# A change to a kernel

A Trainium2 kernel in raw Bass. Each change is traced through the code before it is run; then its result is given, and at the end why.

## The inputs

From the reference program:

~~~python
D_MODEL = 1024
BATCH = 1
SEQ = 256
DEPTH = 2
PLE_DIM = 256
N_EVEN = (DEPTH + 1) // 2
N_ODD = DEPTH // 2
D_FF = 2816
NORM_EPS = 1e-6
LN_EPS = 1e-5
GM_CHUNK = 128
GM_HEADS = 8
GM_HEAD_DIM = 128
GM_WIDTH = GM_HEADS * GM_HEAD_DIM
SSD_HEAD_DIM = 64
SSD_HEADS = 16
SSD_INNER = SSD_HEADS * SSD_HEAD_DIM
SSD_GROUPS = 2
SSD_STATE = 128
SSD_CONV = 4
SSD_CHUNK = 128
SSD_CONV_CH = SSD_INNER + 2 * SSD_GROUPS * SSD_STATE
HYB_IN = 2 * GM_WIDTH + SSD_INNER + SSD_CONV_CH + SSD_HEADS
HYB_OUT = GM_WIDTH + SSD_INNER
MLA_HEADS = 16
MLA_NOPE = 128
MLA_ROPE = 64
MLA_V = 128
MLA_Q_LORA = 256
MLA_KV_LORA = 128
MLA_QK = MLA_NOPE + MLA_ROPE
MLA_IN = MLA_Q_LORA + MLA_KV_LORA + MLA_ROPE
ROPE_BASE = 10000.0
ATTN_BLOCK = 128
kernel_name = "hybrid_gmlp_ssd_mla_macaron"
~~~

The reference program's inputs, by name, type and shape:

~~~text
x: float32 [1, 256, 1024]
p: float32 [2, 1, 256, 256]
positions: int32 [1, 256]
ffn1_pre_g: float32 [2, 1024]
ffn1_w_in: float32 [2, 1024, 5632]
ffn1_w_down: float32 [2, 2816, 1024]
ffn1_post_g: float32 [2, 1024]
mix_pre_g: float32 [2, 1024]
mix_post_g: float32 [2, 1024]
ffn2_pre_g: float32 [2, 1024]
ffn2_w_in: float32 [2, 1024, 5632]
ffn2_w_down: float32 [2, 2816, 1024]
ffn2_post_g: float32 [2, 1024]
ple_pre_g: float32 [2, 1024]
ple_w_gate: float32 [2, 1024, 1024]
ple_w_proj: float32 [2, 256, 1024]
ple_post_g: float32 [2, 1024]
hyb_w_in: float32 [1, 1024, 4624]
gm_ln_g: float32 [1, 1024]
gm_ln_b: float32 [1, 1024]
gm_w_s: float32 [1, 8, 128, 128]
gm_b_s: float32 [1, 8, 128]
ssd_conv_w: float32 [1, 4, 1536]
ssd_conv_b: float32 [1, 1536]
ssd_dt_bias: float32 [1, 16]
ssd_a_log: float32 [1, 16]
ssd_d: float32 [1, 16]
ssd_norm_g: float32 [1, 1024]
hyb_w_out: float32 [1, 2048, 1024]
mla_w_in: float32 [1, 1024, 448]
mla_q_norm_g: float32 [1, 256]
mla_kv_norm_g: float32 [1, 128]
mla_w_uq: float32 [1, 256, 3072]
mla_w_ukv: float32 [1, 128, 4096]
mla_w_out: float32 [1, 2048, 1024]
~~~

## The kernel

This version passes the check below. Parts that the changes do not touch are left out, as marked.

~~~python
from contextlib import ExitStack
import numpy as np
import concourse.bass as bass
from concourse import mybir
D = 1024
SEQ = 256
P = 128
D_FF = 2816
PLE = 256
BANK = 512
UNIT = 2048
RING = 5
KT = D // P
# ... lines 14 to 21 left out
NOPE, ROPE, VD = 128, 64, 128
# ... lines 23 to 28 left out
def hybrid_trunk(nc, stages, a, out):
# ... lines 30 to 34 left out
    for s, (kind, _) in enumerate(stages):
# ... lines 36 to 39 left out
    with ctx:
# ... lines 41 to 48 left out
        raw = place("raw", [P, RING, UNIT])
        WL = place("WL", [P, RING, UNIT], f32r, offset=base)
        WH = place("WH", [P, RING, UNIT], f32r)
        x_at = at[0]
        X = place("X", [P, KT, 2, SEQ], f32r)
        XH, XL = X[:, :, 0, :], X[:, :, 1, :]
# ... lines 55 to 62 left out
        junk = place("junk", [P, D])
# ... lines 64 to 66 left out
        qg_cols = place("qg_cols", [P, KT], offset=c_at + 8192)
# ... lines 68 to 73 left out
        zeros = place("zeros", [P, BANK], bf16, offset=s_at)
# ... lines 75 to 89 left out
        PS = ctx.enter_context(nc.psum_tensor("PS", [P, 8, BANK], f32))
# ... lines 91 to 93 left out
        sems = {}
        def sem(name):
# ... lines 96 to 102 stand in the diff
                     "dve_chain", "pool_chain", "stored"):
            sem(name)
# ... lines 105 to 109 left out
        def load_unit(sp, n):
            if n >= RING:
                sp.wait_ge(sem("w_used"), n - RING + 1)
            sp.dma_start(raw[:, n % RING, :], a["stream"][n, :, :]).then_inc(sem(f"raw{n % RING}"), 16)
        def split_hi(act, n):
            if n >= n_units:
                return
            act.wait_ge(sem(f"raw{n % RING}"), 16 * (n // RING + (1 if n % RING > 1 else 0)))
            act.activation(WH[:, n % RING, :], raw[:, n % RING, :], ACT.Copy).then_inc(sem("w_hi"), 1)
        def split_lo(dve, n):
            if n >= n_units:
                return
            dve.wait_ge(sem("w_hi"), n - 1)
            dve.tensor_tensor(WL[:, n % RING, :], raw[:, n % RING, :], WH[:, n % RING, :],
                              ALU.subtract).then_inc(sem("w_lo"), 1)
        def splitter(eng, split):
            done = [0]
            def split_to(n):
                while done[0] <= n:
                    split(eng, done[0])
                    done[0] += 1
            return done, split_to
        def whole(tile, n):
            return tile[:, n % RING, :]
        def product(pe, out_ap, xh, xl, wh, wl, start, stop):
            pe.matmul(out_ap, xh, wh, start=start, stop=False)
            pe.matmul(out_ap, xl, wh, start=False, stop=False)
            return pe.matmul(out_ap, xh, wl, start=False, stop=stop)
        def tok(t):
            return slice(t * P, (t + 1) * P)
        def split_done(pe, n):
            pe.wait_ge(sem("w_lo"), n + 1)
# ... lines 142 to 150 left out
        def wide(pe, n, t, bank, xh, xl, kt, start, stop, done=None, middle=None):
            split_done(pe, n)
            wh = whole(WH, n).rearrange("p (k n) -> p k n", k=2)
            wl = whole(WL, n).rearrange("p (k n) -> p k n", k=2)
            for c in range(2):
# ... lines 156 to 161 left out
                if (t, c) == (1, 1):
                    ins.then_inc(sem("w_used"), 1)
                elif done:
                    ins.then_inc(sem(done), 1)
        def col(s, t, what):
            c = (2 * s + t) * 8 + what
            return stat[:, c:c + 1]
        SQ, RS = 0, 1
        POST_RS, POST_SQ, POST_EPS = 2, 3, 5
        def post_factor(s):
            return 0.5 if stages[s][0] == "ffn" else 1.0
        def half(a_):
            return slice(a_ * BANK, (a_ + 1) * BANK)
        def source(s, t, b):
            n = 2 * t + b
            if stages[s][0] == "ple":
                return gsb[:, t, half(b)], sem("ple_done"), 4 * sum(k == "ple" for k, _ in stages[:s]) + n + 1
# ... lines 179 to 203 stand in the diff
            else:
                for b in range(2):
                    eng.wait_ge(sem(f"x_in{t}{b}"), 16)
        def pre_square(act, s, t):
            h_ready(act, s, t)
            if t:
                act.wait_ge(sem("pre_sq"), 2 * s + 1)
                if stages[s][0] == "mla":
                    act.wait_ge(sem("ml_sq"), 1)
            elif s:
                act.wait_ge(sem("post_sq"), 4 * s)
            act.activation(junk[:, :], h[:, t, :], ACT.Square, scale=1.0 / 32, accum_out=col(s, t, SQ))\
               .then_inc(sem("pre_sq"), 1)
        def inverse_rms(pool, s, t):
            pool.wait_ge(sem("pre_sq"), 2 * s + t + 1)
# ... lines 219 to 223 left out
        def gained(dve, s, t, b):
            src, ready, value = source(s, t, b)
            dve.wait_ge(ready, value)
            if stages[s][0] != "ple":
                dve.wait_ge(sem("post_sq"), 4 * s + 2 * t + b + 1)
            if (t, b) == (0, 0):
                dve.wait_ge(sem("pg"), 16 * (s + 1))
            dve.tensor_tensor(hn[:, t, half(b)], src, PG[:, half(b)], ALU.mult).then_inc(sem("post_y"), 1)
        def post_mean(dve, s, t):
            dve.wait_ge(sem("post_sq"), 4 * s + 2 * t + 2)
            if stages[s][0] == "ffn":
                dve.wait_ge(sem("pre_rs"), 2 * s + t + 1)
            dve.tensor_scalar(col(s, t, POST_RS), col(s, t, POST_SQ), col(s, t, POST_SQ + 1),
                              col(s, t, POST_EPS) if stages[s][0] == "ffn" else EPS, ALU.add, ALU.add)\
               .then_inc(sem("post_ms"), 1)
# ... lines 239 to 246 left out
        def behind(dve, s, t, between=None):
            for b in range(2):
                if stages[s][0] == "ple":
                    ple_product(dve, s, t, b)
                gained(dve, s, t, b)
# ... lines 252 to 257 stand in the diff
                if s + 1 < NS:
                    normed(dve, s + 1, t, b)
        def normed(dve, s, t, b):
            h_ready(dve, s, t, b)
            if (t, b) == (0, 0):
                dve.wait_ge(sem("qg"), 16 * s)
            dve.tensor_tensor(hn[:, t, half(b)], h[:, t, half(b)], QG[:, half(b)], ALU.mult)\
               .then_inc(sem("hn_done"), 1)
        def x_bank(s, t, a_):
# ... lines 267 to 272 stand in the diff
                    pe.wait_ge(sem("hn_done"), 4 * (s - 1) + 2 * t + a_ + 1)
                else:
# ... lines 275 to 281 stand in the diff
            if s + 1 < NS:
                return lambda half: transpose_x(pe, s + 1, 0, (half,))
        def x_there(pe, s, t, a_):
            pe.wait_ge(sem("x_lo"), 4 * s + (2 * t + a_ if s else 2 * a_ + t) + 1)
        def x_half(tile, t, a_):
            return tile[:, 4 * a_:4 * a_ + 4, tok(t)]
        def x_psum(s, t, a_):
            return PS[:, x_bank(s, t, a_), :].rearrange("p (k n) -> p k n", n=P)
        def x_high(act, s, t, halves=(0, 1)):
            for a_ in halves:
                act.wait_ge(sem("x_tr"), 4 * s + 2 * t + a_ + 1)
                act.activation(x_half(XH, t, a_), x_psum(s, t, a_), ACT.Copy).then_inc(sem("x_hi"), 1)
        def x_low(dve, s, t, halves=(0, 1)):
            for a_ in halves:
                dve.wait_ge(sem("x_hi"), 4 * s + 2 * t + a_ + 1)
                dve.tensor_tensor(x_half(XL, t, a_), x_psum(s, t, a_), x_half(XH, t, a_), ALU.subtract)\
                   .then_inc(sem("x_lo"), 1)
        def first_x_high(act, t, a_):
            if (t, a_) == (0, 0):
                act.wait_ge(sem("qg_cols"), 16)
# ... lines 302 to 315 stand in the diff
            act.activation(mark[:, 4:5], nhalf[:, 0:1], func)
        def boundary_act(act, s, split_to):
            m = first[s] if s < NS else n_units
            post_square(act, s - 1, 0)
            if s == NS:
# ... lines 321 to 352 stand in the diff
            first_x_high(act, 1, 0)
            first_part_hi(act, 2)
            first_x_high(act, 0, 1)
# ... lines 356 to 392 stand in the diff
            first_part_lo(dve, 1)
            first_x_low(dve, 1, 0)
# ... lines 395 to 403 stand in the diff
                post_inverse_rms(pool, s - 1, 1)
            if s == NS:
                return
            for t in range(1 if stages[s][0] == "mla" else 2):
                inverse_rms(pool, s, t)
        def load_gains(pool, s):
            if s:
                pool.wait_ge(sem("post_y"), 4 * s)
            pool.dma_start(PG[:, :], a["post_g"][s, :].partition_broadcast(P)).then_inc(sem("pg"), 16)
            if s + 1 < NS:
                if s:
                    pool.wait_ge(sem("hn_done"), 4 * s)
                pool.dma_start(QG[:, :], a["pre_g"][s + 1, :].partition_broadcast(P)).then_inc(sem("qg"), 16)
# ... lines 417 to 430 stand in the diff
                                name, value = ready[j, q]
                                pe.wait_ge(sem(name), value)
                            kt = 4 * j + q
                            ins = product(pe, PS[:, (A, B)[t], :], XH[:, kt, tok(t)], XL[:, kt, tok(t)],
                                          wh[:, q, :], wl[:, q, :], kt == 0, kt == KT - 1)
                        if (part, t) == (1, 1):
                            ins.then_inc(sem("w_used"), 1)
                        elif (j, part) == (1, 1):
                            ins.then_inc(sem("gate"), 1)
        def ffn_start_pe(pe, f, s, u):
            if s == 0:
                opening_pe(pe)
            lead = 0 if not s else 3 if stages[s - 1][0] == "ple" else 2
# ... lines 444 to 450 stand in the diff
                    transpose_x(pe, s, 1, (1,))
                if not up:
                    x_there(pe, s, t, part)
                if up and part == 0 and t == 1:
                    pe.wait_ge(sem("silu"), 2 * f + 1)
                if (j, t) == (2, 0) and s and stages[s - 1][0] == "ple":
                    pe.wait_ge(sem("ple_sig"), 4 * (stages[s - 1][1] + 1))
                bank = (C, A)[t] if up else (A, B)[t]
                for q in range(4):
# ... lines 460 to 465 stand in the diff
                    ins.then_inc(sem("w_used"), 1)
                elif part == 1:
                    ins.then_inc(sem("up" if up else "gate"), 1)
# ... lines 469 to 477 left out
        def ffn_block_pe(pe, f, v, n):
            gate, up = block_banks(v)
            split_done(pe, n)
            wh = whole(WH, n).rearrange("p (k n) -> p k n", k=KT)
            wl = whole(WL, n).rearrange("p (k n) -> p k n", k=KT)
# ... lines 483 to 494 left out
                ins.then_inc(sem("w_used" if part else "b_gate"), 1)
# ... lines 496 to 533 left out
        def ffn_product_done(eng, name, f, t, n):
            if t == 0:
# ... lines 536 to 543 stand in the diff
                   .then_inc(sem("silu"), 1)
# ... lines 545 to 553 left out
        def ffn_high(act, f):
            act.wait_ge(sem("h_tr"), f + 1)
            act.activation(h_tile(HH), h_bank(), ACT.Copy).then_inc(sem("h_hi"), 1)
# ... lines 557 to 571 left out
        def block_silu(act, f, v):
            act.wait_ge(sem("b_scaled"), block_count(f, v))
            act.activation(sgb[:, v % 2, :], sgb[:, v % 2, :], ACT.Silu).then_inc(sem("b_silu"), 1)
        def block_mult(dve, f, v, n):
            dve.wait_ge(sem("w_used"), n + 1)
# ... lines 577 to 580 left out
        def block_high(act, f, v):
            act.wait_ge(sem("b_act"), block_count(f, v))
            act.activation(BH[:, v % SLOTS, :], actb[:, v % 2, :], ACT.Copy).then_inc(sem("b_hi"), 1)
        def block_low(dve, f, v):
            dve.wait_ge(sem("b_hi"), block_count(f, v))
            dve.tensor_tensor(BL[:, v % SLOTS, :], actb[:, v % 2, :], BH[:, v % SLOTS, :], ALU.subtract)\
# ... lines 587 to 597 stand in the diff
            split_to(u + 7)
# ... lines 599 to 605 left out
            for p in range(8):
# ... lines 607 to 612 left out
                block_silu(act, f, v + 1)
# ... lines 614 to 633 stand in the diff
            ffn_low(dve, f)
# ... lines 635 to 640 left out
            for p in range(8):
# ... lines 642 to 649 left out
                block_mult(dve, f, v + 1, n + 1)
# ... lines 651 to 656 stand in the diff
                    dve.tensor_reduce(RSUM, wsL[:, :, :], mybir.AxisListType.X, ALU.add).then_inc(sem("hy_rsum"), 1)
                if p == 6 and s + 1 < NS and stages[s + 1][0] == "ple":
                    dve.wait_ge(sem("p_hi"), stages[s + 1][1] + 1)
                    dve.tensor_tensor(p_lo[:, :, :], p_raw[:, :, :], p_hi[:, :, :], ALU.subtract)\
# ... lines 661 to 666 stand in the diff
                h_ready(pool, s, 1)
                mla_early(pool)
            if s + 1 < NS and stages[s + 1][0] == "ple":
# ... lines 670 to 672 left out
        def ple_pe(pe, s):
            i, u = stages[s][1], first[s]
            def projected(t, middle=None):
                pe.wait_ge(sem("post_sq"), 4 * (s - 1) + 2 * t + 2)
                pe.wait_ge(sem("post_y"), 4 * (s - 1) + 2 * t + 2)
                wide(pe, u, t, 4 + 2 * t, p_hi, p_lo, 0, True, True, middle=middle)
            def gate(j, t, middle=None):
                if j == 0:
                    x_there(pe, s, t, 1)
                wide(pe, u + 1 + j, t, 2 * t, XH, XL, 2 * j, j == 0, j == 3, "ple_gate" if j == 3 else None, middle)
            def last_gates():
                x_there(pe, s, 1, 1)
                for lo, hi, out_ap in ((0, 512, PS[:, 2, :]), (512, 896, PS[:, 3, 0:384]), (896, 1024, PS[:, 0, 0:P])):
                    if hi == D:
                        pe.wait_ge(sem("ple_sig"), 4 * i + 1)
                    for j in range(4):
                        n = u + 1 + j
                        wh = whole(WH, n).rearrange("p (k n) -> p k n", k=2)
                        wl = whole(WL, n).rearrange("p (k n) -> p k n", k=2)
                        for q in range(2):
                            ins = product(pe, out_ap, XH[:, 2 * j + q, tok(1)], XL[:, 2 * j + q, tok(1)],
                                          wh[:, q, lo:hi], wl[:, q, lo:hi], j == 0 and q == 0, j == 3 and q == 1)
                        if hi == D:
                            ins.then_inc(sem("w_used"), 1)
                    if hi != D:
                        ins.then_inc(sem("ple_gate"), 1)
            pe.wait_ge(sem("p_lo"), i + 1)
# ... lines 700 to 715 stand in the diff
                act.wait_ge(sem("ple_gate"), 3 * i + n + 1)
            else:
                act.wait_ge(sem("w_used"), first[s] + 5)
            act.wait_ge(sem("pre_rs"), 2 * s + t + 1)
            act.activation(gsb[:, t, half(b)], PS[:, n, :], ACT.Sigmoid, scale=col(s, t, RS)).then_inc(sem("ple_sig"), 1)
        def ple_product(dve, s, t, b):
            n = 2 * t + b
            dve.wait_ge(sem("ple_sig"), 4 * stages[s][1] + n + 1)
            dve.tensor_tensor(gsb[:, t, half(b)], PS[:, 4 + n, :], gsb[:, t, half(b)], ALU.mult)\
               .then_inc(sem("ple_done"), 1)
        LAST = (slice(512, 896), slice(896, 1024))
        LAST_SQ = (POST_SQ + 1, 6)
        def last_act(act, s):
# ... lines 729 to 731 left out
            act.wait_ge(sem("post_sq"), 4 * s + 2)
            act.activation(junk[:, half(0)], gsb[:, 1, half(0)], ACT.Square, scale=1.0 / 32,
                           accum_out=col(s, 1, POST_SQ)).then_inc(sem("post_sq"), 1)
# ... lines 735 to 737 left out
                    act.wait_ge(sem("ple_gate"), 3 * i + 4)
                else:
                    act.wait_ge(sem("w_used"), first[s] + 5)
# ... lines 741 to 745 left out
                   .then_inc(sem("post_sq"), 1)
# ... lines 747 to 750 left out
            dve.wait_ge(sem("post_sq"), 4 * s + 3)
# ... lines 752 to 759 left out
            dve.wait_ge(sem("post_sq"), 4 * s + 5)
# ... lines 761 to 817 left out
        CW, CB, BS = smc(0, 48), smc(48, 12), smc(60, 8)
# ... lines 819 to 827 left out
        RSUM = EA[:, 0:8]
# ... lines 829 to 845 left out
        def hyb_pe(pe, s):
            u = first[s]
            def gemm_part(idx, j, t):
# ... lines 849 to 852 left out
                for q in range(4):
                    if (idx, j, t, q) == (1, 0, 0, 2):
                        transpose_x(pe, s, 1, (0,))
                    kt = 4 * j + q
# ... lines 857 to 859 left out
                    ins.then_inc(sem("w_used"), 1)
            def gemm(idx, parts=(0, 1)):
                if parts[0] == 0:
                    gemm_free(pe, idx)
                for j in parts:
                    for t in range(2):
                        gemm_part(idx, j, t)
# ... lines 867 to 893 left out
            def mix(c):
                b = (P1, P2)[c]
                if c == 0:
                    pe.wait_ge(sem("hy_wsm"), 1)
                    pe.wait_ge(sem("hy_ev"), 7)
                else:
                    pe.wait_ge(sem("hy_ev"), 8)
                pe.wait_ge(sem("hy_v"), c + 1)
                for r in range(8):
                    ins = pe.matmul(PS[:, b + r // 4, (r % 4) * P:(r % 4 + 1) * P], wsT[:, r, :],
                                    vt[:, c, r * P:(r + 1) * P], start=True, stop=True)
                ins.then_inc(sem("hy_mix"), 1)
# ... lines 906 to 934 left out
            gemm(3)
# ... lines 936 to 938 left out
            for kt in range(KT):
# ... lines 940 to 946 stand in the diff
                for part in range(2):
# ... lines 948 to 954 stand in the diff
            pe.matmul(PS[:, C, 0:32], tri[:, :], DA, start=True, stop=True)
            pe.matmul(PS[:, C, 32:48], tri[:, P - 1:P].broadcast_to([P, P]), DA[:, 0:HEADS], start=True, stop=True)
            pe.matmul(PS[0:2 * HEADS, C, P:2 * P], DA, tri[:, :], start=True, stop=True).then_inc(sem("hy_acs"), 1)
            gemm(6, (0,))
# ... lines 959 to 972 left out
            def transpose_ya(t):
                pe.wait_ge(sem("hy_ya"), t + 1)
                if t == 0:
                    pe.wait_ge(sem("hy_cbm"), 1)
                    pe.wait_ge(sem("hy_bt"), 1)
                else:
                    pe.wait_ge(sem("hy_yalo"), 1)
                transpose_out(vt, t, "hy_trya")
            def transpose_y(t):
# ... lines 982 to 994 stand in the diff
            diagonal(0, 0)
# ... lines 996 to 1020 left out
        def hyb_act(act, s, done, split_to):
            u = first[s]
            def evacuate(idx):
                act.wait_ge(sem("w_used"), u + 2 * idx + 2)
# ... lines 1025 to 1041 left out
            def first_tap(j):
# ... lines 1043 to 1047 left out
                for q in range(4):
                    c = 4 * j + q
                    ins = act.activation(ca[:, q, :], cx[:, c, 0:SEQ], ACT.Identity, bias=CB[:, c:c + 1],
                                         scale=CW[:, 4 * c:4 * c + 1])
# ... lines 1052 to 1055 left out
            def decay(n):
                if n == 0:
                    act.wait_ge(sem("hy_dea"), 1)
                act.wait_ge(sem("hy_seg"), n + 1)
                act.activation(Eg[:, n % 2, :, :], Eg[:, n % 2, :, :], ACT.Exp).then_inc(sem("hy_exp"), 1)
            def offsets():
# ... lines 1062 to 1064 left out
                for r in range(8):
                    cols = slice(r * P, (r + 1) * P)
                    ins = act.activation(gm_m[:, cols], gm_b[:, cols], ACT.Identity, bias=BS[:, r:r + 1],
                                         scale=RSUM[:, r:r + 1])
# ... lines 1069 to 1110 left out
            act.activation(Btok[:, :], PS[:, C, 0:2 * P], ACT.Copy).then_inc(sem("hy_bt"), 1)
            split_to(u + 18)
# ... lines 1113 to 1119 stand in the diff
                    act.wait_ge(sem("pre_sq"), 2 * s + 2)
                else:
                    act.wait_ge(sem("hy_ysq"), 2)
                for g in range(2):
# ... lines 1124 to 1132 stand in the diff
            split_to(u + 22)
            decay(2)
            decay(3)
            split_to(u + 23)
            act.wait_ge(sem("hy_st"), 1)
            act.activation(stT[:, :, :], pair(CT), ACT.Copy).then_inc(sem("hy_stv"), 1)
# ... lines 1139 to 1143 left out
        def hyb_dve(dve, s, done, split_to):
# ... lines 1145 to 1201 left out
            def gate_v(c):
                dve.wait_ge(sem("hy_mix"), c + 1)
                if c == 0:
                    dve.wait_ge(sem("hy_gm"), 32)
                chain(dve.tensor_tensor(vt[:, c, :], flat_pair((P1, P2)[c]), gm_g[:, :], ALU.mult))
                if c == 0:
                    dve.wait_ge(sem("hy_off"), 1)
                    dve.wait_ge(sem("hy_ev"), 8)
                chain(dve.tensor_tensor(vt[:, c, :], vt[:, c, :], gm_m[:, :], ALU.add))
                v = vt[:, c, :].rearrange("p (a n) -> p a n", a=2)
                dve.tensor_tensor(v, v, ug[:, :, c, :], ALU.mult).then_inc(sem("hy_ya"), 1)
# ... lines 1213 to 1273 left out
            dve.tensor_tensor(DTE, ACS[:, 32:48], ACS[:, 0:HEADS], ALU.subtract).then_inc(sem("hy_dea"), 1)
# ... lines 1275 to 1284 left out
            normalise(1)
            dve.wait_ge(sem("hy_bc"), 1)
# ... lines 1287 to 1294 stand in the diff
            gate_v(1)
            weigh(0, 0)
# ... lines 1297 to 1365 left out
            pool.wait_ge(sem("w_used"), first[s] + 18)
# ... lines 1367 to 1370 left out
                pool.wait_ge(sem("hy_ysq"), 2 * t + 2)
# ... lines 1372 to 1397 left out
        LSQ, LRS = msm[:, 0:4], msm[:, 4:8]
# ... lines 1399 to 1406 left out
        PIECES = [(PA, "turn", None), (PB, "act", None), (PC, "act", None), (PD, "turn", 2), (PB, "act", None),
# ... lines 1408 to 1424 left out
                eng.wait_ge(sem("w_used"), first[s] + PIECES[n][2] + 1)
# ... lines 1426 to 1456 left out
                    ins.then_inc(sem("w_used"), 1)
# ... lines 1458 to 1591 left out
        def empty(n, op):
            def four(tile, h0):
                return tile[:, h0:h0 + 4, :].rearrange("p (a h) n -> p a (h n)", a=2)
            if n in (V00, V01, V10, V11):
                t, part = n // V10, n % 2 == (0 if n < V10 else 1)
# ... lines 1597 to 1604 left out
        def mla_act(act, s, done, split_to):
            u = first[s]
            split_to(u + 3)
            def latent_squares(t):
# ... lines 1609 to 1611 left out
                    act.wait_ge(sem("w_used"), u + 2)
                act.wait_ge(sem("pre_rs"), 2 * s + t + 1)
                act.wait_ge(sem("pre_sq"), 2 * s + t + 1)
                act.activation(junk[:, 0:Q_LORA], PS[:, 2 * t, 0:Q_LORA], ACT.Square, scale=col(s, t, RS),
                               accum_out=LSQ[:, t:t + 1])
                act.activation(junk[:, Q_LORA:Q_LORA + KV_LORA], PS[:, 2 * t, Q_LORA:Q_LORA + KV_LORA], ACT.Square,
                               scale=col(s, t, RS), accum_out=LSQ[:, 2 + t:3 + t]).then_inc(sem("ml_sq"), 1)
                act.activation(krs[:, t, :], PS[:, 2 * t, 384:448], ACT.Copy, scale=col(s, t, RS))\
                   .then_inc(sem("ml_kr"), 1)
            def latents_high(t):
                act.wait_ge(sem("ml_tr"), t + 1)
                act.activation(cTH[:, :, tok(t)], PS[:, 2 * t + 1, 0:384].rearrange("p (k n) -> p k n", n=P), ACT.Copy)\
                   .then_inc(sem("ml_chi"), 1)
            def take(n):
                piece_ready(act, s, n)
                empty(n, lambda dst, src: act.activation(dst, src, ACT.Copy)).then_inc(sem("ml_XA"), 1)
            def rotary_key():
                act.wait_ge(sem("ml_krt"), 1)
                act.wait_ge(sem("ml_kz"), 1)
                act.activation(krT[0:ROPE, 0, :], PS[0:ROPE, C, 0:SEQ], ACT.Copy)
                act.activation(krT[ROPE:P, 1, :], PS[ROPE:P, C, 0:SEQ], ACT.Copy).then_inc(sem("ml_krT"), 1)
            x_high(act, s, 1, (0,))
# ... lines 1634 to 1641 stand in the diff
            take(V00)
# ... lines 1643 to 1681 left out
        def mla_dve(dve, s, done, split_to):
# ... lines 1683 to 1699 left out
                dve.wait_ge(sem("ml_sq"), t + 1)
# ... lines 1701 to 1748 left out
            x_low(dve, s, 1, (1,))
            dve.wait_ge(sem("ml_cg"), 32)
# ... lines 1751 to 1758 stand in the diff
            split_to(u + 4)
# ... lines 1760 to 1792 left out
        def mla_pool(pool, s):
# ... lines 1794 to 1807 left out
            for twice in range(2):
                lo = 384 + ROPE * twice
# ... lines 1810 to 1827 left out
        def prelude_pool(pool):
            if not has_mla:
                return
            pool.dma_start(rp[:, :], a["positions"]).then_inc(sem("rope_pos"), 16)
            pool.dma_start(inv[:, :], a["inv"].partition_broadcast(P)).then_inc(sem("rope_pos"), 16)
        def prelude_act(act):
            if not has_mla:
                return
            act.wait_ge(sem("rope_arg"), 1)
            act.activation(sinT[:, :, :], ang[:, :, :], ACT.Sin)
            act.activation(sh[:, :, :], ang[:, :, :], ACT.Sin, scale=0.5).then_inc(sem("rope_sin"), 1)
        def prelude_dve(dve):
# ... lines 1840 to 1853 left out
        def prelude_dve_end(dve):
            if not has_mla:
                return
            dve.wait_ge(sem("rope_sin"), 1)
            link(dve, "dve_chain", dve.tensor_tensor(sh[:, :, :], sh[:, :, :], sh[:, :, :], ALU.mult))
            dve.tensor_scalar(cosT[:, :, :], sh[:, :, :], -2.0, 1.0, ALU.mult, ALU.add)
        has_mla = any(kind == "mla" for kind, _ in stages)
        PES = {"ffn": ffn_pe, "ple": ple_pe, "hyb": hyb_pe, "mla": mla_pe}
        ACTS = {"ffn": ffn_act, "ple": ple_act, "hyb": hyb_act, "mla": mla_act}
        DVES = {"ffn": ffn_dve, "ple": ple_dve, "hyb": hyb_dve, "mla": mla_dve}
        POOL = {"ffn": ffn_pool, "ple": lambda pool, s: None, "hyb": hyb_pool, "mla": mla_pool}
        block = ctx.enter_context(nc.Block())
# ... lines 1866 to 1885 stand in the diff
                for b in range(2):
                    h_ready(sp, NS, t, b)
                    sp.dma_start(out[tok(t), half(b)], h[:, t, half(b)]).then_inc(sem("stored"), 16)
            sp.wait_ge(sem("stored"), 64)
        @block.gpsimd
        def _(pool):
            pool.memset(zeros[:, :], 0.0).then_inc(sem("zeros"), 1)
# ... lines 1893 to 1895 left out
            pool.affine_select(out=ident[:, :], in_=ident[:, :], compare_op=ALU.not_equal, fill=1.0, base=0,
# ... lines 1897 to 1903 stand in the diff
                    load_gains(pool, s)
                POOL[kind](pool, s)
                if kind == "mla":
# ... lines 1907 to 1909 left out
        def _(act):
            done, split_to = splitter(act, split_hi)
# ... lines 1912 to 1918 left out
        def _(dve):
            done, split_to = splitter(dve, split_lo)
            opening_dve(dve, done)
            for s, (kind, _) in enumerate(stages):
                if s:
                    boundary_dve(dve, s, done, split_to)
                DVES[kind](dve, s, done, split_to)
            boundary_dve(dve, NS, done, split_to)
        def idle_products(pe, n):
            for _ in range(n):
                pe.matmul(PS[:, 7, :], zeros[:, 0:P], zeros[:, :], start=True, stop=True)
# ... lines 1930 to 1936 stand in the diff
                    transpose_x(pe, s, 0, (0,))
                    idle_products(pe, 4)
                    transpose_x(pe, s, 1, (0,))
                    idle_products(pe, 2)
# ... lines 1941 to 1945 left out
def ffn_units(w_in, w_down):
    gate, up = w_in[:, :D_FF], w_in[:, D_FF:]
# ... lines 1948 to 2036 left out
~~~

## The check

Each version is built for the chip and then run in the instruction-level simulator with its race detector on. The run must end, and the outputs must be finite and agree with the reference within bounds. A version can fail by a data race, a semaphore race, a deadlock, NaN or inf, wrong values, a read of memory that it has not written, or a refusal by the build. The simulator fills memory that was never written with NaN and refuses most reads of bytes that still belong to an earlier tile.

## Change 1, to the kernel above

~~~diff
--- before.py
+++ after.py
@@ -96,7 +96,7 @@
             if name not in sems:
                 sems[name] = ctx.enter_context(nc.semaphore(name))
             return sems[name]
-        for name in ("raw0", "raw1", "raw2", "raw3", "raw4", "w_hi", "w_lo", "w_used", "x_in00", "x_in01", "x_in10", "x_in11", "zeros", "consts", "pg", "qg", "qg_cols", "w_part0", "w_part1", "w_part2", "w_part3", "w_part4", "w_part_hi", "w_lo_half",
+        for name in ("raw0", "raw1", "raw2", "raw3", "raw4", "w_hi", "w_lo", "w_used", "x_in00", "x_in01", "x_in10", "x_in11", "zeros", "consts", "pg", "qg", "qg_cols", "w_part0", "w_part1", "w_part2", "w_part3", "x_piece", "w_part_hi", "w_lo_half",
                      "out_done", "ple_done", "post_sq", "post_ms", "post_y", "post_rs", "h_new", "pre_sq", "pre_rs", "hn_done",
                      "x_tr", "x_hi", "x_lo", "gate", "silu", "up", "acted", "h_tr", "h_hi", "h_lo",
                      "rs_tr", "rs_there", "b_gate", "b_gsum", "b_usum", "b_scaled", "b_silu", "b_act", "b_hi", "b_lo",
@@ -179,25 +179,25 @@
             if n == 3:
                 return PS[:, 7, :], sem("w_used"), first[s] + N_UNITS[stages[s][0]]
             return PS[:, 4 + n, :], sem("out_done"), 3 * sum(k != "ple" for k, _ in stages[:s]) + n + 1
-        def post_square(act, s, t, between=None):
+        def post_square(act, s, t):
             for b in range(2):
                 if stages[s][0] == "ple":
                     ple_sigmoid(act, s, t, b)
-            if between is not None:
-                between()
             for b in range(2):
-                src, ready, value = source(s, t, b)
-                act.wait_ge(ready, value)
-                if t:
-                    act.wait_ge(sem("post_sq"), 4 * s + b + 1)
-                elif stages[s][0] == "hyb":
-                    act.wait_ge(sem("hy_ysq"), 4)
-                elif stages[s][0] == "mla":
-                    act.wait_ge(sem("ml_sq"), 2)
-                else:
-                    act.wait_ge(sem("pre_sq"), 2 * s + 2)
-                act.activation(junk[:, half(b)], src, ACT.Square, scale=1.0 / 32 / post_factor(s),
-                               accum_out=col(s, t, POST_SQ + b)).then_inc(sem("post_sq"), 1)
+                post_square_half(act, s, t, b)
+        def post_square_half(act, s, t, b):
+            src, ready, value = source(s, t, b)
+            act.wait_ge(ready, value)
+            if t:
+                act.wait_ge(sem("post_sq"), 4 * s + b + 1)
+            elif stages[s][0] == "hyb":
+                act.wait_ge(sem("hy_ysq"), 4)
+            elif stages[s][0] == "mla":
+                act.wait_ge(sem("ml_sq"), 2)
+            else:
+                act.wait_ge(sem("pre_sq"), 2 * s + 2)
+            act.activation(junk[:, half(b)], src, ACT.Square, scale=1.0 / 32 / post_factor(s),
+                           accum_out=col(s, t, POST_SQ + b)).then_inc(sem("post_sq"), 1)
         def h_ready(eng, s, t, b=1):
             if s:
                 eng.wait_ge(sem("h_new"), 4 * (s - 1) + 2 * t + b + 1)
@@ -252,6 +252,8 @@
             post_mean(dve, s, t)
             if between is not None:
                 between()
+            updates(dve, s, t)
+        def updates(dve, s, t):
             dve.wait_ge(sem("post_rs"), 2 * s + t + 1)
             for b in range(2):
                 update_h(dve, s, t, b)
@@ -267,6 +269,8 @@
             if s == 0:
                 return 2 + 2 * t + a_
             return (2 * t if t == 0 or stages[s][0] != "ffn" else 4) + a_
+        def first_x(t, a_, q):
+            return PS[:, t if a_ == 0 and q > 1 else x_bank(0, t, a_), q * P:(q + 1) * P]
         def transpose_x(pe, s, t, halves=(0, 1)):
             for a_ in halves:
                 if s:
@@ -275,7 +279,7 @@
                     pe.wait_ge(sem(f"x_in{t}{a_}"), 16)
                 for q in range(4):
                     kt = 4 * a_ + q
-                    ins = pe.transpose(PS[:, x_bank(s, t, a_), q * P:(q + 1) * P],
+                    ins = pe.transpose(PS[:, x_bank(s, t, a_), q * P:(q + 1) * P] if s else first_x(t, a_, q),
                                        (hn if s else h)[:, t, kt * P:(kt + 1) * P], ident[:, :])
                 ins.then_inc(sem("x_tr"), 1)
         def next_x(pe, s):
@@ -302,14 +306,18 @@
             act.wait_ge(sem("x_tr"), 2 * a_ + t + 1)
             for q in range(4):
                 kt = 4 * a_ + q
-                ins = act.activation(XH[:, kt, tok(t)], PS[:, x_bank(0, t, a_), q * P:(q + 1) * P], ACT.Copy,
-                                     scale=qg_cols[:, kt:kt + 1])
+                ins = act.activation(XH[:, kt, tok(t)], first_x(t, a_, q), ACT.Copy, scale=qg_cols[:, kt:kt + 1])
+                if (a_, q) == (0, 1):
+                    ins.then_inc(sem("x_piece"), 1)
             ins.then_inc(sem("x_hi"), 1)
         def first_x_low(dve, t, a_):
-            dve.wait_ge(sem("x_hi"), 2 * a_ + t + 1)
             for q in range(4):
                 kt = 4 * a_ + q
-                ins = dve.scalar_tensor_tensor(XL[:, kt, tok(t)], PS[:, x_bank(0, t, a_), q * P:(q + 1) * P],
+                if (a_, q) == (0, 0):
+                    dve.wait_ge(sem("x_piece"), t + 1)
+                elif q == 2 * (1 - a_):
+                    dve.wait_ge(sem("x_hi"), 2 * a_ + t + 1)
+                ins = dve.scalar_tensor_tensor(XL[:, kt, tok(t)], first_x(t, a_, q),
                                                qg_cols[:, kt:kt + 1], XH[:, kt, tok(t)], ALU.mult, ALU.subtract)
             ins.then_inc(sem("x_lo"), 1)
         def load_table(act, func):
@@ -321,32 +329,55 @@
                 last_act(act, s - 1)
                 return
             if stages[s - 1][0] == "ple":
+                split_to(m + 1)
                 x_high(act, s, 0, (0,))
-                split_to(m + 1)
+                ple_sigmoid(act, s - 1, 1, 0)
                 x_high(act, s, 0, (1,))
                 split_to(m + 2)
+                ple_sigmoid(act, s - 1, 1, 1)
+                post_square_half(act, s - 1, 1, 0)
+                split_to(m + 3)
+                post_square_half(act, s - 1, 1, 1)
+                pre_square(act, s, 0)
+                load_table(act, ACT.Silu)
+                x_high(act, s, 1)
+                pre_square(act, s, 1)
+                return
+            elif stages[s][0] == "mla":
+                split_to(m + 2)
+                post_square_half(act, s - 1, 1, 0)
+                x_high(act, s, 0)
+                post_square_half(act, s - 1, 1, 1)
+                pre_square(act, s, 0)
+                split_to(m + 3)
+                return
             else:
                 split_to(m + 2)
                 x_high(act, s, 0)
-            post_square(act, s - 1, 1, (lambda: split_to(m + 3)) if stages[s - 1][0] == "ple" else None)
+            post_square(act, s - 1, 1)
             pre_square(act, s, 0)
             split_to(m + 3)
-            if stages[s][0] == "mla":
-                return
             x_high(act, s, 1)
             pre_square(act, s, 1)
             if stages[s][0] == "ffn":
                 load_table(act, ACT.Silu)
-        PARTS = [(0, 0, 512), (0, 512, 1024), (0, 1024, 2048), (1, 0, 1024), (1, 1024, 2048)]
-        def part_of(tile, i):
-            n, lo, hi = PARTS[i]
+        LOADS = [(0, 0, 1024), (0, 1024, 2048), (1, 0, 1024), (1, 1024, 2048)]
+        PARTS = [(0, 0, 512), (0, 512, 1024), (0, 1024, 2048), (1, 0, 512), (1, 512, 1024), (1, 1024, 2048),
+                 (2, 0, 1024), (2, 1024, 2048)]
+        LAST_PARTS = (2, 5, 7)
+        def part_of(tile, part):
+            n, lo, hi = part
             return tile[:, n, lo:hi]
         def first_part_hi(act, i):
-            act.wait_ge(sem(f"w_part{i}"), 16)
-            act.activation(part_of(WH, i), part_of(raw, i), ACT.Copy).then_inc(sem("w_part_hi"), 1)
+            n, lo, _ = PARTS[i]
+            if n < 2:
+                act.wait_ge(sem(f"w_part{2 * n + lo // 1024}"), 16)
+            else:
+                act.wait_ge(sem("raw2"), 16)
+            act.activation(part_of(WH, PARTS[i]), part_of(raw, PARTS[i]), ACT.Copy).then_inc(sem("w_part_hi"), 1)
         def opening_act(act, done, split_to):
             act.wait_ge(sem("consts"), 1)
-            load_table(act, ACT.Copy)
+            load_table(act, ACT.Silu)
             first_x_high(act, 0, 0)
             first_part_hi(act, 0)
             first_part_hi(act, 1)
@@ -356,37 +387,53 @@
             first_x_high(act, 1, 1)
             first_part_hi(act, 3)
             first_part_hi(act, 4)
-            done[0] = 2
-            split_to(2)
+            first_part_hi(act, 5)
             pre_square(act, 0, 0)
-            pre_square(act, 0, 1)
-            load_table(act, ACT.Silu)
+            first_part_hi(act, 6)
+            first_part_hi(act, 7)
+            done[0] = 3
         def boundary_dve(dve, s, done, split_to):
             m = first[s] if s < NS else n_units
             before = stages[s - 1][0]
-            split_to(m if before == "ple" else m + 1)
+            split_to(m if before in ("ple", "hyb") else m + 1)
             behind(dve, s - 1, 0)
             if s == NS:
                 last_dve(dve, s - 1)
                 return
-            x_low(dve, s, 0, (0,))
             if before == "ple":
                 split_to(m + 1)
+                x_low(dve, s, 0, (0,))
+                x_low(dve, s, 0, (1,))
+                ple_product(dve, s - 1, 1, 0)
+                split_to(m + 2)
+                gained(dve, s - 1, 1, 0)
+                ple_product(dve, s - 1, 1, 1)
+                split_to(m + 3)
+                post_mean(dve, s - 1, 1)
+                gained(dve, s - 1, 1, 1)
+                updates(dve, s - 1, 1)
+                x_low(dve, s, 1)
+                return
+            x_low(dve, s, 0, (0,))
+            if stages[s][0] == "mla":
+                gained(dve, s - 1, 1, 0)
             x_low(dve, s, 0, (1,))
             if stages[s][0] == "mla":
-                behind(dve, s - 1, 1)
+                post_mean(dve, s - 1, 1)
+                gained(dve, s - 1, 1, 1)
+                updates(dve, s - 1, 1)
                 x_low(dve, s, 1, (0,))
                 return
-            if before == "ple":
-                split_to(m + 2)
-            behind(dve, s - 1, 1, lambda: split_to(m + 3 if before == "ple" else m + 2))
+            if before == "hyb":
+                split_to(m + 1)
+            behind(dve, s - 1, 1, lambda: split_to(m + 2))
             x_low(dve, s, 1, (0,))
             split_to(m + 3)
             x_low(dve, s, 1, (1,))
         def first_part_lo(dve, i):
             dve.wait_ge(sem("w_part_hi"), i + 1)
-            dve.tensor_tensor(part_of(WL, i), part_of(raw, i), part_of(WH, i), ALU.subtract)\
-               .then_inc(sem("w_lo" if i in (2, 4) else "w_lo_half"), 1)
+            dve.tensor_tensor(part_of(WL, PARTS[i]), part_of(raw, PARTS[i]), part_of(WH, PARTS[i]), ALU.subtract)\
+               .then_inc(sem("w_lo" if i in LAST_PARTS else "w_lo_half"), 1)
         def opening_dve(dve, done):
             first_x_low(dve, 0, 0)
             first_part_lo(dve, 0)
@@ -395,9 +442,9 @@
             first_part_lo(dve, 2)
             first_x_low(dve, 0, 1)
             first_x_low(dve, 1, 1)
-            first_part_lo(dve, 3)
-            first_part_lo(dve, 4)
-            done[0] = 2
+            for i in range(3, 8):
+                first_part_lo(dve, i)
+            done[0] = 3
         def boundary_pool(pool, s):
             if s:
                 post_inverse_rms(pool, s - 1, 0)
@@ -417,14 +464,14 @@
         SLOTS = 4
         def opening_pe(pe):
             ready = {(0, 0): ("w_lo_half", 1), (0, 1): ("w_lo_half", 2), (0, 2): ("w_lo", 1),
-                     (1, 0): ("w_lo_half", 3), (1, 2): ("w_lo", 2)}
+                     (1, 0): ("w_lo_half", 3), (1, 1): ("w_lo_half", 4), (1, 2): ("w_lo", 2)}
             for j in range(2):
                 wh = whole(WH, j).rearrange("p (k n) -> p k n", k=4)
                 wl = whole(WL, j).rearrange("p (k n) -> p k n", k=4)
                 for part in range(2):
                     for t in range(2):
-                        if j == 0 and (part, t) in ((0, 1), (1, 0)):
-                            transpose_x(pe, 0, part, (1,))
+                        if (j, part) == (0, 1):
+                            transpose_x(pe, 0, t, (1,))
                         x_there(pe, 0, t, j)
                         for q in (2 * part, 2 * part + 1):
                             if t == 0 and (j, q) in ready:
@@ -444,7 +491,8 @@
             for j, t in lagged(range(4) if s else (2, 3), lead):
                 up, part = j // 2, j % 2
                 n = u + j
-                split_done(pe, n)
+                if s or j > 2:
+                    split_done(pe, n)
                 wh = whole(WH, n).rearrange("p (k n) -> p k n", k=4)
                 wl = whole(WL, n).rearrange("p (k n) -> p k n", k=4)
                 if s and (j, t) == (0, 1):
@@ -460,6 +508,10 @@
                     if s and (j, t, q) == (lead, 0, 2):
                         transpose_x(pe, s, 1, (0,))
                     kt = part * 4 + q
+                    if (s, j, t, q) == (0, 2, 0, 0):
+                        pe.wait_ge(sem("w_lo_half"), 5)
+                    if (s, j, t, q) == (0, 2, 0, 2):
+                        split_done(pe, n)
                     ins = product(pe, PS[:, bank, :], XH[:, kt, tok(t)], XL[:, kt, tok(t)],
                                   wh[:, q, :], wl[:, q, :], kt == 0, kt == KT - 1)
                 if t == 1:
@@ -536,8 +588,10 @@
                 eng.wait_ge(sem(name), f + 1)
             else:
                 eng.wait_ge(sem("w_used"), n + 1)
-        def ffn_silu(act, s, f, n):
+        def ffn_silu(act, s, f, n, between=None):
             for t in range(2):
+                if t and between is not None:
+                    between()
                 ffn_product_done(act, "gate", f, t, n)
                 act.wait_ge(sem("pre_rs"), 2 * s + t + 1)
                 act.activation(sg[:, t, :], PS[:, (A, B)[t], :], ACT.Silu, scale=col(s, t, RS))\
@@ -587,11 +641,11 @@
                .then_inc(sem("b_lo"), 1)
         def ffn_act(act, s, done, split_to):
             f, u = stages[s][1], first[s]
-            split_to(u + 4 if s else u + 3)
-            ffn_silu(act, s, f, u + 1)
+            after_ple = s > 0 and stages[s - 1][0] == "ple"
+            split_to(u + 3 if s == 0 or after_ple else u + 4)
+            ffn_silu(act, s, f, u + 1, (lambda: split_to(u + 4)) if after_ple else
+                     (lambda: pre_square(act, 0, 1)) if s == 0 else None)
             split_to(u + 5)
-            if s == 0:
-                prelude_act(act)
             rs_row_act(act, f)
             split_to(u + 6)
             block_silu(act, f, 0)
@@ -614,20 +668,17 @@
                 if not last:
                     split_to(n + 5)
                 block_high(act, f, v + 1)
+                if s == 0 and p == 1:
+                    prelude_act(act)
                 if p == 6 and s + 1 < NS and stages[s + 1][0] == "ple":
                     act.wait_ge(sem("p_loaded"), 16 * (stages[s + 1][1] + 1))
                     act.activation(p_hi[:, :, :], p_raw[:, :, :], ACT.Copy).then_inc(sem("p_hi"), 1)
             split_to(u + 34)
         def ffn_dve(dve, s, done, split_to):
             f, u = stages[s][1], first[s]
-            split_to(u + 4 if s else u + 3)
-            if s == 0:
-                prelude_dve(dve)
             split_to(u + 5 if s else u + 4)
             ffn_mult(dve, f, u + 3)
             split_to(u + 5)
-            if s == 0:
-                prelude_dve_end(dve)
             block_scale(dve, f, 0)
             split_to(u + 6)
             block_mult(dve, f, 0, u + 4)
@@ -651,6 +702,10 @@
                 if not last:
                     split_to(n + 5)
                 block_low(dve, f, v + 1)
+                if s == 0 and p == 0:
+                    prelude_dve(dve)
+                if s == 0 and p == 2:
+                    prelude_dve_end(dve)
                 if p == 3 and s + 1 < NS and stages[s + 1][0] == "hyb":
                     dve.wait_ge(sem("hy_wsm"), 2)
                     dve.wait_ge(sem("hy_small"), 32)
@@ -661,6 +716,8 @@
                        .then_inc(sem("p_lo"), 1)
             split_to(u + 34)
         def ffn_pool(pool, s):
+            if s == 0:
+                prelude_pool(pool)
             if s + 1 < NS and stages[s + 1][0] == "hyb":
                 hyb_early(pool)
             if s + 1 < NS and stages[s + 1][0] == "mla":
@@ -700,16 +757,31 @@
             projected(0)
             gate(0, 0)
             projected(1, lambda half: transpose_x(pe, s, 1, (half,)))
-            for j in range(1, 4):
-                gate(j, 0)
             turn_next = next_x(pe, s)
             if turn_next is None:
+                for j in range(1, 4):
+                    gate(j, 0)
                 last_gates()
                 return
+            gate(1, 0)
             gate(0, 1)
+            gate(2, 0)
+            gate(3, 0)
             gate(1, 1)
-            gate(2, 1, lambda q: q == 1 and turn_next(0))
-            gate(3, 1, lambda q: q == 0 and turn_next(1))
+            for c in range(2):
+                for j in (2, 3):
+                    n = u + 1 + j
+                    wh = whole(WH, n).rearrange("p (k n) -> p k n", k=2)
+                    wl = whole(WL, n).rearrange("p (k n) -> p k n", k=2)
+                    for q in range(2):
+                        ins = product(pe, PS[:, 2 + c, :], XH[:, 2 * j + q, tok(1)], XL[:, 2 * j + q, tok(1)],
+                                      wh[:, q, half(c)], wl[:, q, half(c)], False, j == 3 and q == 1)
+                    if c:
+                        ins.then_inc(sem("w_used"), 1)
+                    elif j == 3:
+                        ins.then_inc(sem("ple_gate"), 1)
+                    if (c, j) != (0, 2) and (c, j) != (1, 3):
+                        turn_next(c)
         def ple_sigmoid(act, s, t, b):
             i, n = stages[s][1], 2 * t + b
             if n < 3:
@@ -940,7 +1012,7 @@
                 ins = pe.matmul(PS[0:2 * HEADS, P1, :], dt_parts[:, kt, :, :].rearrange("p a h -> p (a h)"),
                                 X[:, kt, :, :].rearrange("p a n -> p (a n)"), start=kt == 0, stop=kt == KT - 1)
             ins.then_inc(sem("hy_dtp"), 1)
-            gemm(4, (0,))
+            gemm(4)
             pe.wait_ge(sem("hy_dtc"), 1)
             pe.wait_ge(sem("hy_both"), 1)
             for t in range(2):
@@ -948,7 +1020,6 @@
                     ins = pe.matmul(PS[:, P1, t * HEADS:(t + 1) * HEADS], dtT[:, part * SEQ + t * P:part * SEQ + (t + 1) * P],
                                     both[:, :], start=part == 0, stop=part == 1)
             ins.then_inc(sem("hy_dtt"), 1)
-            gemm(4, (1,))
             gemm(5)
             pe.wait_ge(sem("hy_da"), 1)
             pe.wait_ge(sem("hy_cx"), 3)
@@ -982,13 +1053,13 @@
                 pe.wait_ge(sem("hy_yn"), t + 1)
                 pe.wait_ge(sem("hy_yoff" if t == 0 else "hy_ylo"), 1)
                 transpose_out(xs, t, "hy_try")
+            mix(0)
             gemm_free(pe, 8)
             gemm_part(8, 0, 0)
+            mix(1)
             gemm_part(8, 0, 1)
-            mix(0)
-            mix(1)
+            transpose_ya(0)
             gemm_part(8, 1, 0)
-            transpose_ya(0)
             gemm_part(8, 1, 1)
             out_unit(0, 0)
             transpose_ya(1)
@@ -1113,7 +1184,7 @@
             decay(0)
             act.activation(DTE, DTE, ACT.Exp)
             act.activation(EA, ACS[:, HEADS:2 * HEADS], ACT.Exp).then_inc(sem("hy_dte"), 1)
-            split_to(u + 19)
+            decay(1)
             def squares(t):
                 act.wait_ge(sem("hy_y"), 2 * t + 2)
                 if t == 0:
@@ -1124,9 +1195,8 @@
                     act.activation(junk[:, g * BANK:(g + 1) * BANK], xs[:, t, g * BANK:(g + 1) * BANK], ACT.Square,
                                    accum_out=GQ[:, 2 * t + g:2 * t + g + 1]).then_inc(sem("hy_ysq"), 1)
             out_high(0, 0, "hy_trya", "hy_yahi")
-            decay(1)
+            split_to(u + 19)
             evacuate(8)
-            split_to(u + 20)
             out_high(1, 0, "hy_trya", "hy_yahi")
             split_to(u + 21)
             squares(0)
@@ -1287,8 +1357,8 @@
             dve.tensor_tensor(cbm[:, :, :], PS[:, T, :].rearrange("p (n l) -> p n l", l=P),
                               tri[:, :].unsqueeze(1).broadcast_to([P, 4, P]), ALU.mult).then_inc(sem("hy_cbm"), 1)
             split_to(u + 17)
+            gate_v(0)
             segment(0, 0)
-            gate_v(0)
             segment(0, 1)
             split_to(u + 18)
             out_low(0, 0, "hy_yahi", "hy_yalo")
@@ -1634,8 +1704,8 @@
             latent_squares(0)
             x_high(act, s, 1, (1,))
             pre_square(act, s, 1)
+            latents_high(0)
             split_to(u + 4)
-            latents_high(0)
             latent_squares(1)
             split_to(u + 5)
             latents_high(1)
@@ -1751,8 +1821,8 @@
             latents(0)
             split_to(u + 2)
             latents_low(0)
+            split_to(u + 3)
             latent_means(1)
-            split_to(u + 3)
             latents(1)
             latents_low(1)
             turn(0)
@@ -1866,20 +1936,19 @@
         @block.sync
         def _(sp):
             def load_part(i):
-                n, lo, hi = PARTS[i]
-                sp.dma_start(part_of(raw, i), a["stream"][n, :, lo:hi]).then_inc(sem(f"w_part{i}"), 16)
+                n, lo, hi = LOADS[i]
+                sp.dma_start(part_of(raw, LOADS[i]), a["stream"][n, :, lo:hi]).then_inc(sem(f"w_part{i}"), 16)
             def load_x(t, b):
                 sp.dma_start(h[:, t, half(b)], a["x"][tok(t), half(b)]).then_inc(sem(f"x_in{t}{b}"), 16)
             load_x(0, 0)
             sp.dma_start(qg_cols[:, :], a["pre_g0"]).then_inc(sem("qg_cols"), 16)
             load_part(0)
+            load_x(1, 0)
             load_part(1)
-            load_x(1, 0)
-            load_part(2)
             load_x(0, 1)
             load_x(1, 1)
+            load_part(2)
             load_part(3)
-            load_part(4)
             for n in range(2, n_units):
                 load_unit(sp, n)
             for t in range(2):
@@ -1897,7 +1966,6 @@
                                pattern=[[-1, P]], channel_multiplier=1)
             pool.affine_select(out=tri[:, :], in_=tri[:, :], compare_op=ALU.is_ge, fill=0.0, base=0,
                                pattern=[[1, P]], channel_multiplier=-1).then_inc(sem("consts"), 1)
-            prelude_pool(pool)
             for s, (kind, _) in enumerate(stages):
                 boundary_pool(pool, s)
                 if kind != "mla":
@@ -1930,7 +1998,7 @@
         @block.tensor
         def _(pe):
             pe.wait_ge(sem("zeros"), 1)
-            idle_products(pe, 7)
+            idle_products(pe, 6)
             pe.wait_ge(sem("consts"), 1)
             for s, (kind, _) in enumerate(stages):
                 if s == 0:
~~~

### Trace

1. The hunks, in the diff's order:
- Semaphores: `w_part4` goes, `x_piece` comes.
- `post_square` is split into `post_square_half`, and `between` goes.
- `updates` is cut out of `behind`.
- `first_x` puts q 2,3 of half 0 of the first X in bank t. `transpose_x`, `first_x_high` and `first_x_low` follow, with `x_piece` incremented after q = 1.
- `boundary_act` is reordered for ple and mla.
- `LOADS` has 4 entries and `PARTS` has 8 over units 0, 1 and 2. `first_part_hi` picks its semaphore from the unit and offset.
- `opening_act` ends with `done[0] = 3`, and token 1's `pre_square` leaves it.
- `boundary_dve` is reordered. `opening_dve` runs parts 3 to 7 and sets `done[0] = 3`.
- `opening_pe` gets (1,1) at `w_lo_half` 4. `ffn_start_pe` replaces `split_done` for unit 2 by `w_lo_half` 5, then `split_done`.
- `ffn_silu` gets `between`. The split positions in `ffn_act` and `ffn_dve` move, and the prelude pieces move into the block loop and `ffn_pool`.
- `ple_pe` loops its last two units by column half. `hyb_pe`, `hyb_act`, `hyb_dve`, `mla_act` and `mla_dve` are reordered.
- SP loads are reordered, and `idle_products` runs 6 instead of 7.

2. Does each part wait for its own load? The index is `2 * n + lo // 1024`. Parts 0 and 1 give 0, part 2 gives 1, parts 3 and 4 give 2, and part 5 gives 3. The loads (0,0,1024), (0,1024,2048), (1,0,1024), (1,1024,2048) carry exactly those numbers. Parts 6 and 7 wait `raw2` at 16, which `load_unit(sp, 2)` supplies. Unit 7 reuses slot 2 and waits 16 * (1 + 1) = 32, which fits the two loads on `raw2`.

3. Low-part counts. `LAST_PARTS` (2, 5, 7) raise `w_lo` to 1, 2, 3. Parts 0, 1, 3, 4, 6 raise `w_lo_half` to 1, 2, 3, 4, 5. PE waits half 1 and 2 for (0,0) and (0,1), `w_lo` 1 for (0,2), half 3 and 4 for (1,0) and (1,1), `w_lo` 2 for (1,2), half 5 for unit 2 q 0 and `split_done(2)` = 3 for q 2. Unit 2 columns 0:1024 are q 0 and 1. All agree.

4. Is bank t free when the opening products start in it? If A and B are banks 0 and 1, product t writes the bank that held `first_x(t, 0, 2)` and q 3. `x_there(pe, 0, t, 0)` waits `x_lo` at t + 1, which comes on DVE's last read. That read follows `x_hi`, which Act's last piece raises. The first read of q 0 and 1 waits `x_piece` t + 1, incremented by Act's q = 1 instruction, with q 0 ahead of it on a strict FIFO queue. For q = 2 DVE waits `x_hi` t + 1. For a_ = 1, `q == 2 * (1 - a_)` is q = 0, so the wait precedes all reads. Those waits order the bank.

5. Does the whole-unit splitter still agree with `done[0] = 3`? The high side is `act.activation(WH[:, n % RING, :], ...).then_inc(sem("w_hi"), 1)`, and the low side is `dve.wait_ge(sem("w_hi"), n - 1)`. Neither line is in the diff. `first_part_hi` increments `w_part_hi`, not `w_hi`.
Before: `done[0] = 2`, so unit 2 makes `w_hi` 1 and DVE waits 1. Unit n makes it n - 1, exactly the wait.
After: the first call of `split_hi` is for unit 3 and makes `w_hi` 1. Unit 4 makes 2, and unit n makes n - 2.

6. First trips with these numbers. DVE's first split is unit 3 and waits `w_hi` 2, thus Act's unit 4. `ffn_act` for s = 0 does `split_to(u + 3)`, giving 1, then `ffn_silu`, then `split_to(u + 5)`, giving 2 and 3. Act's silu needs `gate` and `w_used`, from units 0 and 1, which are ready without DVE's unit 3. The pre-RMS wait is met too, since `between` squares token 1 before the t = 1 silu. So unit 3 gets its low part late, but not wrongly: the wait is stricter, so it creates no race.
DVE's unit 4 waits 3 (Act unit 5), and unit 5 waits 4 (Act unit 6). `block_scale(dve, f, 0)` stands behind DVE's `split_to(u + 5)`, while Act reaches unit 6 after `rs_row_act` and before `block_silu(act, f, 0)`. DVE's unit 6 waits 5, Act's unit 7, behind `block_silu`. The body between is left out, so an exact early cycle cannot be fixed from print.

7. The last trip needs no hidden line. `splitter` calls each unit once, in order, and returns at `n >= n_units`. Act raises `w_hi` for units 3 to n_units - 1, n_units - 3 increments in all. DVE at n = n_units - 1 waits n_units - 2. The value never comes. A hidden extra increment of `w_hi` would have had to exist in the earlier code too, where the printed equality leaves no role for it, and no changed line adds one.
With DVE stopped there, `w_lo` stays at n_units - 1, while PE's `split_done` on the last unit asks n_units. Output then never finishes, and SP waits for `h_new`. If the lag closes a loop earlier through a `split_to` behind a dependent wait, it is the same kind of stop.

8. Remaining places. The second `pre_square` at s = 0 still waits `pre_sq` 1 for `junk`, and Pool's `inverse_rms` waits 2. In `ple_pe`, j = 2,3 with c = 1 raise `w_used` once each, and `ple_gate` rises once at c = 0, j = 3, making 3 with t = 0's two, matching `3 * i + n + 1` for n = 2. Three `turn_next` conditions: (0,2) no, (0,3) turns half 0, (1,2) turns half 1, (1,3) no, so one each. The n = 3 sigmoid waits `w_used` first + 5, given by j = 3. In the hyb stage `mix(0)` now precedes the products of `gemm_part(8, ...)`; `gate_v(0)` waits `hy_mix` 1, and its bank neighbours are partly left out. The prelude's buffers are placed in unprinted lines, so their overlap cannot be judged.

9. Weighing. The handoff between `split_hi` and `split_lo` is off by one on every schedule, and the final DVE split can never be released. Unseen reuse in the prelude or the hyb reorder is only a possible earlier race. The forecast is a hang, with DVE waiting on `w_hi` for a count that Act never reaches.

Verdict before the run: it deadlocks (chance of passing: 3 in 100).

### Result

The version deadlocked.

~~~text
DeadlockException: Deadlock detected!
simulate(): machine quiescent with 27 timeline(s) still parked — deadlock:
  core 0 I-172: parked on SemWait { wait: SyncWait { sync_type: semaphore, id: 107, ant_name: Some("w_used"), wait_mode: sem_ge_imm, wait_value: Some(12), wait_reg: None }, receive_overhead_ns: 0 }
  core 0 I-2054: parked on SemWait { wait: SyncWait { sync_type: semaphore, id: 105, ant_name: Some("w_hi"), wait_mode: sem_ge_imm, wait_value: Some(10), wait_reg: None }, receive_overhead_ns: 7 }
  core 0 I-4458: parked on SemWait { wait: SyncWait { sync_type: semaphore, id: 106, ant_name: Some("w_lo"), wait_mode: sem_ge_imm, wait_value: Some(12), wait_reg: None }, receive_overhead_ns: 12 }
  core 0 I-557: parked on SemWait { wait: SyncWait { sync_type: semaphore, id: 127, ant_name: Some("post_ms"), wait_mode: sem_ge_imm, wait_value: Some(1), wait_reg: None }, receive_overhead_ns: 35 }
[cut]
~~~

## Trying a fix

Steps 5 and 7 found it. I-2054, waiting `w_hi` 10, is DVE's split of unit 11, although Act's unit 11 makes only 9. I-4458, waiting `w_lo` 12, is PE wanting that unit. The rest of the message is cut. The wait must be n - 2.

~~~diff
--- before.py
+++ after.py
@@ -120,5 +120,5 @@
             if n >= n_units:
                 return
-            dve.wait_ge(sem("w_hi"), n - 1)
+            dve.wait_ge(sem("w_hi"), n - 2)
             dve.tensor_tensor(WL[:, n % RING, :], raw[:, n % RING, :], WH[:, n % RING, :],
                               ALU.subtract).then_inc(sem("w_lo"), 1)
~~~

Unit 3 now waits 1, which its own Act split raises, and the last unit waits n_units - 2, the final count. The lower wait still covers the unit read, so it opens no race. Units 0 to 2 go by `w_part_hi`. The risk is a second fault that the early stop hid: the moved prelude's buffers, or the reordered hyb and mla stages, rest on left-out lines. Chance of passing: 84 in 100.

The patched version passed the check.

The run confirms that the patch cures the hang; the patched version was not run on a chip. The forecast's "the last unit waits n_units - 2, the final count" is false: unit n_units - 1 now waits n_units - 3, which is the final count. "The wait must be n - 2" is too strong, since one extra `w_hi` increment in the opening would also serve. Nothing of the change is given up, and no hunk was tested alone.

## Why change 1 failed

A counted wait has to cover its producer's increment, and the increments that reach its value must not depend on work behind the wait. Before the change the splitter began at unit 2, so unit n's high split raised the count to exactly n - 1. After the change it began at unit 3 and raised the count to n - 2, while DVE still waited for n - 1. DVE's unit n therefore needed Act's unit n + 1, and for the last unit no such split exists. A chip would hang too: the Trainium skill's "Debugging Trainium Hangs" lists unsatisfiable semaphore waits as a cause of hangs.

The trace in hindsight. The forecast of a hang was right, and step 5 decided it.

Step 7's "`w_lo` stays at n_units - 1" is false for this run: DVE stopped at unit 11, with `w_lo` at 11. Its "SP waits for `h_new`" is false for this run too: PE could not finish unit 11, so `w_used` stayed below the 12 that SP needs to load unit 16. Its proviso "If the lag closes a loop earlier" is what happened. Which work held Act before unit 12 is not shown.

Step 8's "Three `turn_next` conditions" is false: one condition is tested at four places and admits two calls, at (0, 3) and (1, 2).

Step 6 left the early cycle open because of left-out lines, and the result settles that there is one. The hyb and prelude doubts of step 8 rested on left-out lines, and the patched version passes the check with that code unchanged.

To carry over. When a change adds increments to a counted semaphore or takes some away, recompute every wait on that semaphore whose value is an offset from a loop or unit number, at the first unit that still uses it and at the last.
